# A change to a kernel

A Trainium2 kernel in Tile. Each change is traced through the code before it is run; then its result is given, and at the end why.

## The inputs

From the reference program:

~~~python
D_MODEL = 1024
BATCH = 1
SEQ = 256
DEPTH = 2
CHUNK = 64
N_A = DEPTH // 2
N_B = DEPTH - N_A
RET_HEADS = 4
RET_QK_DIM = D_MODEL // RET_HEADS
RET_V_DIM = 2 * D_MODEL // RET_HEADS
ROPE_BASE = 10000.0
FOX_HEADS = 16
FOX_HEAD_DIM = D_MODEL // FOX_HEADS
Q_BLOCK = 128
FORGET_BIAS = 3.0
D_FF = 2816
N_EXPERTS = 8
TOP_K = 2
D_FF_EXPERT = 3584
N_DENSE = (DEPTH + 1) // 2
N_MOE = DEPTH // 2
EPS = 1e-6
kernel_name = "yoco_retention_fox_moe_trunk"
_drawn_inputs = setup_inputs
def setup_inputs(seed: int = 0) -> dict:
    key = jax.random.key(seed)
    ks = jax.random.split(key, 32)
    D = D_MODEL
    f32 = jnp.float32
    def nrm(k, shape):
        return jax.random.normal(k, shape, f32)
    def w(k, shape, fan_in, scale=1.0):
        return nrm(k, shape) * (scale * fan_in ** -0.5)
    return {
        "x": nrm(ks[0], (BATCH, SEQ, D)),
        "c": nrm(ks[1], (BATCH, D)),
        "ada_w": w(ks[2], (DEPTH, D, 6 * D), D, 0.5),
        "ada_b": 0.02 * nrm(ks[3], (DEPTH, 6 * D)),
        "norm_g": 1.0 + 0.01 * nrm(ks[4], (DEPTH, 2, D)),
        "ret_w_in": w(ks[5], (N_A, D, 6 * D), D),
        "ret_w_o": w(ks[6], (N_A, 2 * D, D), 2 * D),
        "kv_ada_w": w(ks[7], (D, 2 * D), D, 0.5),
        "kv_ada_b": 0.02 * nrm(ks[8], (2 * D,)),
        "kv_norm_g": 1.0 + 0.01 * nrm(ks[9], (D,)),
        "fox_w_kv": w(ks[10], (D, 2 * D), D),
        "fox_w_f": w(ks[11], (D, FOX_HEADS), D),
        "fox_b_f": FORGET_BIAS + 0.1 * nrm(ks[12], (FOX_HEADS,)),
        "fox_w_qg": w(ks[13], (N_B, D, 2 * D), D),
        "fox_w_o": w(ks[14], (N_B, D, D), D),
        "ffn_w_gate": w(ks[15], (N_DENSE, D, D_FF), D),
        "ffn_w_up": w(ks[16], (N_DENSE, D, D_FF), D),
        "ffn_w_down": w(ks[17], (N_DENSE, D_FF, D), D_FF),
        "router_w": w(ks[18], (N_MOE, D, N_EXPERTS), D),
        "router_b": 0.01 * nrm(ks[19], (N_MOE, N_EXPERTS)),
        "moe_w_gate": w(ks[20], (N_MOE, N_EXPERTS, D, D_FF_EXPERT), D),
        "moe_w_up": w(ks[21], (N_MOE, N_EXPERTS, D, D_FF_EXPERT), D),
        "moe_w_down": w(ks[22], (N_MOE, N_EXPERTS, D_FF_EXPERT, D), D_FF_EXPERT),
        "final_ada_w": w(ks[23], (D, 2 * D), D, 0.5),
        "final_ada_b": 0.02 * nrm(ks[24], (2 * D,)),
        "final_norm_g": 1.0 + 0.01 * nrm(ks[25], (D,)),
    }
def setup_inputs(seed=0):
    import zlib
    import numpy as np
    out = dict(_drawn_inputs(seed))
    spreads = {}
    factors = {'norm_g': 4.051,
     'kv_ada_b': 7.619,
     'kv_norm_g': 8.0,
     'fox_w_f': 3.667,
     'fox_b_f': 8.0,
     'router_b': 4.41,
     'final_norm_g': 34.59,
     'final_ada_b': 2.995}
    for name, (base, spread) in spreads.items():
        noise = np.random.default_rng([zlib.crc32(name.encode()), seed]).standard_normal(out[name].shape)
        drawn = base * np.exp(spread * noise) if base else spread * noise
        out[name] = __import__('jax').numpy.asarray(drawn.astype(out[name].dtype))
    for name, factor in factors.items():
        out[name] = (out[name] * factor).astype(out[name].dtype)
    return out
~~~

## The kernel

This version passes the check below. Parts that the changes do not touch are left out, as marked.

~~~python
from contextlib import ExitStack
from functools import partial
import numpy as np
import concourse.bass as bass
import concourse.tile as tile
from concourse import mybir
from concourse._compat import with_exitstack
F32 = mybir.dt.float32
F32R = mybir.dt.float32r
I32 = mybir.dt.int32
AF = mybir.ActivationFunctionType
OP = mybir.AluOpType
AX = mybir.AxisListType
PSUM = bass.MemoryType.PSUM
D, S, KT, TT = 1024, 256, 8, 2
EPS = 1e-6
RH, CHUNK = 4, 64
FH = 16
DFF, NE, DFE = 2816, 8, 3584
NEG = -1e30
def constants():
    f = np.float32
# ... lines 23 to 41 left out
def trunk(ctx: ExitStack, tc: tile.TileContext, x, c, ada_w, ada_b, norm_g, ret_w_in, ret_w_o,
# ... lines 43 to 46 left out
    mm, vec, act = nc.tensor.matmul, nc.vector, nc.scalar
    def pool(name, bufs=1, **kw):
        return tc.tile_pool(name=name, bufs=bufs, reuse_waits="tile", **kw)
    keep = ctx.enter_context(pool("keep"))
    ps = ctx.enter_context(pool("ps", space=PSUM))
    wp = ctx.enter_context(pool("wp"))
    BANKS = {"mm": 4, "at": 4}
    def bank(shape, name="pm", tag="mm"):
        return ps.tile(shape, F32, tag=tag, bufs=BANKS[tag], name=name)
    def row_bcast(src, offset, n):
        return bass.AP(tensor=src.tensor, offset=src.offset + offset, ap=[[0, 128], [1, n]])
    def rearr(src, offset, pitch, kt, n):
        return bass.AP(tensor=src.tensor, offset=src.offset + offset,
                       ap=[[pitch, 128], [128 * pitch, kt], [1, n]])
    class Ring:
        def __init__(self, tag, dtype, n):
            self.tag, self.dtype, self.n = tag, dtype, 0
            self.base, self.more, self.phase = [(wp, n)], [], None
        def extend(self, p, n, phase):
            self.more, self.phase, self.n = [(p, n)], phase, 0
        def size(self, phase):
            return sum(k for _, k in self.slots(phase))
        def slots(self, phase):
            return (self.more if phase is not None and phase == self.phase else []) + self.base
        def tile(self, shape, phase=None):
            slots = self.slots(phase)
            i = self.n % sum(k for _, k in slots)
            self.n += 1
            for p, k in slots:
                if i < k:
                    return p.tile(shape, self.dtype, tag=self.tag, bufs=k, name=self.tag)
                i -= k
    NR, NW = 4, 6
    rawr, hir, lor = Ring("raw", F32, NR), Ring("whi", F32R, NW), Ring("wlo", F32R, NW)
    class Stream:
        def __init__(self):
            self.items, self.loaded, self.used, self.h = [], 0, 0, 0
            self.raws, self.made, self.spare = {}, [], 2
        def load(self, upto):
            while self.loaded < min(upto, len(self.items)):
                it = self.items[self.loaded]
                raw = rawr.tile(it["shape"], it.get("phase"))
                nc.sync.dma_start(raw, it["src"])
                self.raws[self.loaded] = raw
                self.loaded += 1
        def step(self, later):
# ... lines 93 to 107 left out
            hi = hir.tile(hs, it["phase"])
            act.copy(hi, part)
            lo = lor.tile(hs, it["phase"])
# ... lines 111 to 115 left out
        def done(self):
            del self.raws[self.used]
            self.used += 1
        def fill(self, spare, steps):
            later = []
            while self.used < len(self.items) and steps > 0:
                it = self.items[self.used]
                if "use" not in it and len(self.made) >= hir.size(it["phase"]) - spare:
                    break
                self.step(later)
                steps -= 1
            return later
        def half(self, steps=3):
            while not self.made:
                self.start()
            w = self.made.pop(0)
            later = self.fill(self.spare, steps)
            tick()
            for f in later:
                f()
            return w
        def start(self):
            later = []
            self.step(later)
            for f in later:
                f()
    stream = Stream()
    side, queue = [], []
    def tick():
        for g in side[::-1]:
            if next(g, "end") == "end":
                side.remove(g)
        if queue:
            g = queue.pop(0)
            if next(g, "end") != "end":
                side.append(g)
    def flush():
        while side or queue:
            tick()
    def split(hi, lo, src):
        act.copy(hi, src)
        vec.tensor_tensor(lo, src, hi.bitcast(F32), op=OP.subtract)
# ... lines 158 to 164 left out
    crow = xp.tile([8, 128], F32, name="crow")
    nc.sync.dma_start(crow, c.rearrange("b (k p) -> (b k) p", p=128))
    cm = keep.tile([128, 904], F32, name="cm")
    nc.sync.dma_start(cm[:, :256], misc[:, :256])
    ident, ones, tri, stri, iota = (cm[:, i * 128:(i + 1) * 128] for i in range(5))
    fmask, prio = cm[:, 640:896], cm[:, 896:904]
    xt = xp.tile([128, TT, D], F32, name="xt")
    nc.sync.dma_start(xt, x.rearrange("b (t p) d -> p (b t) d", p=128))
    invd = keep.tile([128, 1], F32, name="invd")
    vec.memset(invd, 1.0 / D)
    epsc = keep.tile([128, 1], F32, name="epsc")
    vec.memset(epsc, EPS)
    csil = keep.tile([128, KT], F32, name="csil")
    vcol = keep.tile([128, 152], F32, name="vcol")
    ng = lambda i: vcol[:, 112 + i * 8:120 + i * 8]
    kvg = vcol[:, 144:152]
    hT = np1.tile([128, KT, S], F32, name="hT")
    wf = keep.tile([128, KT, FH], F32, name="wf")
    bf = keep.tile([128, FH], F32, name="bf")
    rw = keep.tile([128, KT, NE], F32, name="rw")
    rb_ = keep.tile([NE, 1], F32, name="rb_")
    cols, rowp, early_rows = {}, [], []
    def ada_add(acc, raw, kt, kt0=0):
        if kt == kt0:
            vec.tensor_scalar(acc, raw[:, kt % 2, :], csil[:, kt:kt + 1], None, op0=OP.mult)
        else:
            vec.scalar_tensor_tensor(acc, raw[:, kt % 2, :], csil[:, kt:kt + 1], acc, op0=OP.mult, op1=OP.add)
    def ada_acc():
        return np1.tile([128, D], F32, tag="adaacc", bufs=4, name="adaacc")
    def ada_col(acc, key, bias):
# ... lines 195 to 199 left out
        t = keep.tile([128, 8], F32, name=f"ada_{key}")
# ... lines 201 to 204 left out
        vec.tensor_tensor(t, t, bias, op=OP.add)
        cols[key] = t
    def ada_row(acc, key, off, plus, times):
        t = keep.tile([128, D], F32, name=key)
        off_t = rowp[0].tile([128, D], F32, tag="rowb", name="rowb")
# ... lines 210 to 217 left out
        if times is not None:
            g = rowp[0].tile([128, D], F32, tag="rowb", name="rowg")
# ... lines 220 to 225 left out
    def col_sum(m, block, v, start, stop):
        if start and m % 4 == 0:
            pcs.append(bank([128, 4], name="pc", tag="at"))
        mm(pcs[m // 4][:, m % 4:m % 4 + 1], block, v, start=start and m % 4 == 0, stop=stop, skip_group_check=True)
    def first_items(name):
        src, off, pitch, _ = ada_src(0, name)
        acc = first[name] = ada_acc()
        on_pe = (0, 2) if name == "sh1" else ()
        def use(raw, kt):
            if kt in on_pe:
                for m in range(8):
                    col_sum(m, raw[:, kt % 2, m * 128:(m + 1) * 128], csil[:, kt:kt + 1], kt == on_pe[0], False)
                return
            if name == "sc1" or kt < KT - 2:
                ada_add(acc, raw, kt, 1 if 0 in on_pe else 0)
                return
            sl = slice(kt % 2 * 512, kt % 2 * 512 + 512)
            for k in range(2):
                vec.scalar_tensor_tensor(acc[:, sl], raw[:, k, sl], csil[:, KT - 2 + k:KT - 1 + k], acc[:, sl],
                                         op0=OP.mult, op1=OP.add)
        return [dict(src=rearr(src, off + s * 256 * pitch, pitch, 2, D), shape=[128, 2, D],
                     use=lambda raw, k, s=s: use(raw, 2 * s + k)) for s in range(4)]
    ADA = ("sh1", "sc1", "g1", "sh2", "sc2", "g2")
    def ada_src(l, name):
        i = ADA.index(name)
        return ada_w, l * D * 6 * D + i * D, 6 * D, vcol[:, l * 48 + i * 8:l * 48 + i * 8 + 8]
    kept = []
    def gap():
        if kept:
            g = kept.pop(0)
            next(g)
            next(g)
            queue.append(g)
            queue.extend(kept)
            kept.clear()
    def ada_items(src, offset, pitch, finish, keep_back=False, rows=False):
# ... lines 262 to 267 left out
                def late():
                    yield
                    yield
                    yield from finish(hold["acc"])
# ... lines 272 to 279 left out
    def ada_cols(l, name, keep_back=False):
        src, off, pitch, bias = ada_src(l, name)
        return ada_items(src, off, pitch, lambda acc: ada_col(acc, f"{name}_{l}", bias), keep_back)
    def kv_cols(i, key, keep_back=False):
        return ada_items(kv_ada_w, i * D, 2 * D,
                         lambda acc: ada_col(acc, key, vcol[:, 96 + i * 8:104 + i * 8]), keep_back)
    def rows(src, off, pitch, key, bias, plus, times):
        return ada_items(src, off, pitch, lambda acc: ada_row(acc, key, bias, plus, times), rows=True)
    def gain(key, g, name):
        t = keep.tile([128, KT], F32, name=name)
        vec.scalar_tensor_tensor(t, cols[key], 1.0, g, op0=OP.add, op1=OP.mult)
        return t
    K8, K4, K2 = ([128, KT, 256], "n"), ([128, 4, 512], "k"), ([128, 2, D], "n")
    def want(src, offset, pitch, kind, phase=None):
        shape, by = kind
        return [dict(src=rearr(src, offset, pitch, shape[1], shape[2]), shape=shape, by=by, phase=phase)]
    def want4(src, offset, pitch, phase=None):
        return sum((want(src, offset + hf * 512 * pitch, pitch, K4, phase) for hf in range(2)), [])
    def mixed(weights, others, lo, hi):
        res, done = [], 0
        for i, w in enumerate(weights):
            res.append(w)
            upto = min(len(others), max(0, -(-len(others) * (i + 1 - lo) // max(1, hi - lo))))
            res += others[done:upto]
            done = max(done, upto)
        return res + others[done:]
    NJ, EJ = DFF // 256, DFE // 512
# ... lines 307 to 346 left out
    def rsqrt(p, v, shape, name):
        iv = p.tile(shape, I32, name=name + "i", tag="rs_i", bufs=2)
        y = p.tile(shape, F32, name=name + "y", tag="rs_y", bufs=2)
        t = p.tile(shape, F32, name=name + "t", tag="rs_t", bufs=2)
        vec.tensor_scalar(iv, v.bitcast(I32), 1, None, op0=OP.logical_shift_right)
        vec.tensor_scalar(iv, iv, -1.0, 1597463007.0, op0=OP.mult, op1=OP.add)
        g = iv.bitcast(F32)
        for _ in range(3):
# ... lines 355 to 359 left out
    def newton(r, u, v):
        vec.reciprocal(r, v)
        vec.tensor_tensor(u, u, r, op=OP.mult)
        vec.tensor_tensor(u, u, r, op=OP.mult)
        vec.scalar_tensor_tensor(r, u, 1.5, r, op0=OP.add, op1=OP.mult)
    class Norm:
        def __init__(self, p):
            self.p, self.sq, self.n = p, [], 0
            self.st = bank([128, TT], name="st", tag="at")
            self.v = p.tile([128, TT], F32, name="nv")
        def square(self, kt):
            if kt == 0:
                act.activation(self.v[:, 0:1], epsc, AF.Sqrt)
            sq = self.p.tile([128, S], F32, tag="mt", bufs=8, name="sq")
            act.activation(sq, hT[:, kt, :], AF.Square)
            self.sq.append(sq)
        def sum(self, upto=KT):
            while self.n < min(upto, len(self.sq)):
                for t in range(TT):
                    mm(self.st[:, t:t + 1], self.sq[self.n][:, t * 128:(t + 1) * 128], invd,
                       start=(self.n == 0 and t == 0), stop=(self.n == KT - 1), skip_group_check=True)
                self.n += 1
        def finish(self, fillers=(gap, gap)):
# ... lines 383 to 387 left out
            r = p.tile([128, TT], F32, name="nr")
            u = p.tile([128, TT], F32, name="nu")
            vec.tensor_scalar(u, self.st, EPS, -0.5, op0=OP.add, op1=OP.mult)
            newton(r, u, v)
            dg = p.tile([128, TT, 128], F32, name="dg")
# ... lines 393 to 397 left out
        def modulate(self, g, sh, hi, lo=None):
            ts = []
            for kt in range(KT):
                t = self.p.tile([128, S], F32, tag="mt", bufs=8, name="mt")
# ... lines 402 to 411 left out
    def run(gen):
        for _ in gen:
            pass
    PASSES = ((0, 0), (1, 0), (0, 1))
    def proj_b(dst, xs, first=False):
        if first:
            w = [stream.half(), stream.half()]
# ... lines 419 to 430 left out
    def proj_a(dsts, w, xs, kt0, nk, first, last):
        for t, dst in enumerate(dsts):
            for k in range(nk):
                for i, (a, b) in enumerate(PASSES):
                    mm(dst, xs[b][:, kt0 + k, t * 128:t * 128 + 128], w[a][:, k, :],
                       start=(first and k == 0 and i == 0), stop=(last and k == nk - 1 and i == 2))
    def proj_a4(dsts, xs):
        for i in range(4):
            proj_a(dsts, stream.half(), xs, i * 2, 2, i == 0, i == 3)
# ... lines 440 to 455 left out
    def accs():
        return [bank([128, 2, S], name=f"acc{i}") for i in range(4)]
    vrow = xp.tile([128, 2, 128], F32, name="vrow")
# ... lines 459 to 467 left out
    for kt in range(0, KT, 2):
        px = bank([128, 2, S], name="px")
# ... lines 470 to 477 left out
    for _ in range(4):
# ... lines 479 to 484 left out
    for _ in range(5):
# ... lines 486 to 490 left out
    for _ in range(4):
# ... lines 492 to 494 left out
    with ExitStack() as st:
        rp = st.enter_context(rpool("rp"))
        ah = rp.tile([128, KT, S], F32R, name="ah")
        al = rp.tile([128, KT, S], F32R, name="al")
        sh = keep.tile([128, KT], F32, name="ada_sh1_0")
# ... lines 500 to 513 left out
        rot = rp.tile([128, 2, S], F32, name="rot")
# ... lines 515 to 517 left out
        def rotary(name, first=False):
            pq = bank([128, 2, S], name="pq")
            proj_b(pq, xs, first)
            t1 = rp.tile([128, 2, S], F32, tag="rt1", name="rt1")
            t2 = rp.tile([128, 2, S], F32, tag="rt2", name="rt2")
            q = rp.tile([128, 2, S], F32, tag=name, bufs=2, name=name)
            vec.tensor_tensor(t1, pq, rot[:, None, 0, :].to_broadcast([128, 2, S]), op=OP.mult)
            vec.tensor_tensor(t2, pq, rot[:, None, 1, :].to_broadcast([128, 2, S]), op=OP.mult)
            vec.tensor_tensor(q[:, 0, :], t1[:, 0, :], t2[:, 1, :], op=OP.subtract)
            vec.tensor_tensor(q[:, 1, :], t1[:, 1, :], t2[:, 0, :], op=OP.add)
            return q
        def token_major(name, fn):
            dst = [bank([128, 512], name="pa") for _ in range(TT)]
            proj_a4(dst, xs)
            o = rp.tile([128, TT, 512], F32, tag=name, bufs=2, name=name)
            for t in range(TT):
                act.activation(o[:, t, :], dst[t], fn)
            return o
        def mix(h, q, k, v, sg, dec):
# ... lines 537 to 541 left out
            sd = rp.tile([128, 384], F32, tag="sd", bufs=1, name="sd")
# ... lines 543 to 549 left out
            mv = rp.tile([128, TT, 2], F32, tag="mv", bufs=2, name="mv")
            for t in range(TT):
                bs = rp.tile([128, 6], F32, tag="bs", bufs=2, name="bs")
                vec.bn_stats(bs, po[t])
                vec.bn_aggr(mv[:, t, :], bs)
            var = rp.tile([128, TT], F32, tag="var", bufs=2, name="var")
# ... lines 556 to 564 left out
            zh = rp.tile([128, 4, S], F32R, tag="zh", bufs=3, name="zh")
            zl = rp.tile([128, 4, S], F32R, tag="zl", bufs=3, name="zl")
# ... lines 567 to 575 left out
        for h in range(RH):
# ... lines 577 to 582 left out
            dec = rp.tile([128, 384], F32, tag="dec", bufs=2, name="dec")
# ... lines 584 to 598 left out
    with ExitStack() as st:
        fp = st.enter_context(rpool("fp"))
        mh = fp.tile([128, KT, S], F32R, name="mh")
        ml = fp.tile([128, KT, S], F32R, name="ml")
# ... lines 603 to 606 left out
        for j in range(NJ + 1):
            if j < NJ:
                pg = bank([128, 2, S], name="pg", tag="at")
                proj_b(pg, xs, j == 0)
                hd = fp.tile([128, 2, S], F32, tag="hd", bufs=2, name="hd")
# ... lines 612 to 615 left out
                hh = fp.tile([128, 2, S], F32R, tag="hh", bufs=2, name="hh")
                hl = fp.tile([128, 2, S], F32R, tag="hl", bufs=2, name="hl")
# ... lines 618 to 626 left out
    with ExitStack() as st:
        xp2 = st.enter_context(rpool("xp2"))
        kh = xp2.tile([128, KT, S], F32R, tag="kh", name="kh")
        kl = xp2.tile([128, KT, S], F32R, tag="kl", name="kl")
        qh = xp2.tile([128, KT, S], F32R, name="qh")
        ql = xp2.tile([128, KT, S], F32R, name="ql")
# ... lines 633 to 638 left out
        Ft = xp2.tile(S3, F32, name="Ft")
        Fh = xp2.tile([FH, 384], F32R, name="Fh")
        Fl = xp2.tile([FH, 384], F32R, name="Fl")
        nsel = xp2.tile([FH, FH], F32R, name="nsel")
        wfh = xp2.tile([128, KT, FH], F32R, name="wfh")
        wfl = xp2.tile([128, KT, FH], F32R, name="wfl")
        def forget():
# ... lines 646 to 650 left out
            fT = xp2.tile([128, S], F32, tag="fz2", bufs=2, name="fT")[0:FH, :]
# ... lines 652 to 657 left out
            fz, fa, fe, fu, fl, fr = (xp2.tile(S3, F32, name=n) for n in ("fz", "fa", "fe", "fu", "fl", "fr"))
# ... lines 659 to 677 left out
            yield
            pF = bank(S3, name="pF", tag="at")
            mm(pF[:, 0, :], tri, fz[:, 0, :], start=True, stop=True)
            mm(pF[:, 1, :], ones, fz[:, 0, :], start=True, stop=False)
# ... lines 682 to 684 left out
            yield
            pFT = bank([FH, 384], name="pFT", tag="at")
            for i, t in enumerate((0, 0, 1)):
                nc.tensor.transpose(pFT[:, i * 128:(i + 1) * 128], Ft[:, t, :], ident)
            split(Fh, Fl, pFT)
            yield
        def early():
            yield from norm.modulate(Gq, cols["sh1_1"], qh, ql)
        kT = xp2.tile([128, KT, S], F32, name="fkT")
        def keys(j):
            pk = bank([128, 2, S], name="pk")
            proj_b(pk, kv, j == 0)
            act.copy(kT[:, 2 * j:2 * j + 2, :], pk)
        def queries(j):
            pk = bank([128, 2, S], name="pk")
            proj_b(pk, xs)
            q = xp2.tile([128, 2, S], F32, tag="fqT", bufs=2, name="fqT")
            act.activation(q, pk, AF.Copy, scale=0.125)
            return q
        def inverse(sg):
            yield
            for n in range(4):
                part = sg[:, n * 128:(n + 1) * 128]
                vec.tensor_scalar(part, part, 1.0, None, op0=OP.add)
                vec.reciprocal(part, part)
                yield
        def out_gates(j):
            pk = bank([128, 2, S], name="pk")
            proj_b(pk, xs)
            sg = xp2.tile([128, 2, S], F32, tag="fsg", bufs=2, name="fsg")
            act.activation(sg, pk, AF.Exp, scale=-1.0)
            sgs[j] = sg
            side.append(inverse(sg.rearrange("p k n -> p (k n)")))
        def values(n):
            dst = [bank([128, 512], name="pv2") for _ in range(TT)]
            proj_a4(dst, kv)
            for t in range(TT):
                act.copy(vv[:, t, n * 512:(n + 1) * 512], dst[t])
        sgs, os_ = {}, {}
        def head(h, q):
# ... lines 725 to 727 left out
            sel = nsel[:, h:h + 1].to_broadcast([FH, 128])
            pS = bank([128, 384], name="pS", tag="at")
            mm(pS, sel, Fh, start=True, stop=False, skip_group_check=True)
            mm(pS, sel, Fl, start=False, stop=False, skip_group_check=True)
            for t, sl in enumerate((slice(0, 128), slice(128, 384))):
                mm(pS[:, sl], q[b0:b0 + 64, i, t * 128:t * 128 + 128], kT[b0:b0 + 64, kt, 0:t * 128 + 128],
                   start=False, stop=True, skip_group_check=True)
            dm = xp2.tile([128, 384], F32, tag="dm", bufs=4, name="dm")
# ... lines 736 to 739 left out
            mx = xp2.tile([128, 2], F32, tag="mx", bufs=4, name="mx")
            vec.tensor_reduce(mx[:, 0:1], dm[:, 0:128], axis=AX.X, op=OP.max, negate=True)
            vec.tensor_reduce(mx[:, 1:2], dm[:, 128:384], axis=AX.X, op=OP.max, negate=True)
            sm = xp2.tile([128, 2], F32, tag="sm", bufs=4, name="sm")
# ... lines 744 to 749 left out
            yield
            pT = bank([128, 384], name="pT", tag="at")
            for b in range(3):
                nc.tensor.transpose(pT[:, b * 128:(b + 1) * 128], dm[:, b * 128:(b + 1) * 128], ident)
            pts = xp2.tile([128, 384], F32, tag="pts", bufs=2, name="pts")
            act.copy(pts, pT)
            yield
            if h % 2 == 0:
                os_[h // 2] = bank([128, S], name="oT", tag="at")
            oT = os_[h // 2]
            vs = slice(h * 64, h * 64 + 64)
# ... lines 761 to 763 left out
            if h % 2:
                z = xp2.tile([128, S], F32, tag="fz2", bufs=2, name="fz2")
                vec.tensor_tensor(z, oT, sgs[j][:, i, :], op=OP.mult)
                act.copy(fzh[:, h // 2, :], z)
                yield
                vec.tensor_tensor(fzl[:, h // 2, :], z, fzh[:, h // 2, :].bitcast(F32), op=OP.subtract)
            yield
        side.append(early())
        keys(0)
        split(wfh, wfl, wf)
        keys(1)
        keys(2)
        side.append(forget())
        keys(3)
        vv = xp2.tile([128, TT, D], F32, name="vv")
        values(0)
        values(1)
        fzh = xp2.tile([128, KT, S], F32R, tag="kh", name="fzh")
        fzl = xp2.tile([128, KT, S], F32R, tag="kl", name="fzl")
# ... lines 783 to 787 left out
        for j in range(4):
# ... lines 789 to 791 left out
            out_acc(acc, (fzh[:, 2 * j:2 * j + 2, :], fzl[:, 2 * j:2 * j + 2, :]), 2, j == 0, j == 3,
                    cols.get("g1_1"), norm)
    mo = ctx.enter_context(rpool("mo"))
    wp2 = ctx.enter_context(rpool("wp2"))
    rawr.extend(wp2, 5, "moe")
    mth = mo.tile([128, TT, D], F32R, name="mth")
    mtl = mo.tile([128, TT, D], F32R, name="mtl")
    htok = mo.tile([128, TT, D], F32, name="htok")
    gates = mo.tile([128, TT, NE], F32, name="gates")
    posm = mo.tile([128, TT, NE], F32, name="posm")
    flag = mo.tile([128, 1], I32, name="flag")
    stream.load(stream.used + rawr.size("moe"))
    with ExitStack() as st:
        rt = st.enter_context(rpool("rt"))
        strir, onesr = (rt.tile([128, 128], F32R, name=n) for n in ("strir", "onesr"))
        act.copy(strir, stri)
        act.copy(onesr, ones)
        phts = []
        def turn_h(t):
            for n in range(2):
                pm = bank([128, 4, 128], name="pht")
                for k in range(4):
                    nc.tensor.transpose(pm[:, k, :], hT[:, n * 4 + k, t * 128:(t + 1) * 128], ident)
                phts.append((htok[:, t, n * 512:(n + 1) * 512], pm.rearrange("p k n -> p (k n)")))
        norm.finish([partial(turn_h, 0), partial(turn_h, 1)])
        for dst, src in phts[:2]:
            act.copy(dst, src)
        m32 = rt.tile([128, KT, S], F32, name="m32")
        run(norm.modulate(gain("sc2_1", ng(3), "G11"), cols["sh2_1"], m32))
        for dst, src in phts[2:]:
            act.copy(dst, src)
        pl = bank([NE, S], name="pl", tag="at")
        for kt in range(KT):
            mm(pl, rw[:, kt, :], m32[:, kt, :], start=(kt == 0), stop=(kt == KT - 1))
        for f in stream.fill(0, 1):
            f()
        lgT = rt.tile([NE, S], F32, name="lgT")
        act.activation(lgT, pl, AF.Identity, bias=rb_)
        pms = []
        for t in range(TT):
            for n in range(2):
# ... lines 833 to 835 left out
                pm = pm.rearrange("p k n -> p (k n)")
                sl = slice(n * 512, (n + 1) * 512)
                act.copy(mth[:, t, sl], pm)
                pms.append((mtl[:, t, sl], pm, mth[:, t, sl].bitcast(F32)))
        sh3 = [128, TT, NE]
        b8 = lambda a: a[:, :, None].to_broadcast(sh3)
        lg = bank(sh3, name="lg", tag="at")
        for t in range(TT):
            nc.tensor.transpose(lg[:, t, :], lgT[:, t * 128:(t + 1) * 128], ident[0:NE, 0:NE])
        prb = prio[:, None, :].to_broadcast(sh3)
        def top(src, name):
            m = mo.tile([128, TT], F32, name=name + "m")
            vec.tensor_reduce(m, src, axis=AX.X, op=OP.max)
            eq = rt.tile(sh3, F32, name=name + "e")
            vec.tensor_tensor(eq, src, b8(m), op=OP.is_equal)
            vec.tensor_tensor(eq, eq, prb, op=OP.mult)
            pm_ = rt.tile([128, TT], F32, name=name + "p")
            vec.tensor_reduce(pm_, eq, axis=AX.X, op=OP.max)
            oh = mo.tile(sh3, F32, name=name + "o")
            vec.tensor_tensor(oh, eq, b8(pm_), op=OP.is_equal)
            return m, oh
        m1, oh1 = top(lg, "t1")
        lg2 = rt.tile(sh3, F32, name="lg2")
        vec.scalar_tensor_tensor(lg2, oh1, -3e38, lg, op0=OP.mult, op1=OP.add)
        m2, oh2 = top(lg2, "t2")
        sel = rt.tile(sh3, F32R, name="sel")
        vec.tensor_tensor(sel, oh1, oh2, op=OP.add)
        for o, pm, hi in pms[:2]:
            vec.tensor_tensor(o, pm, hi, op=OP.subtract)
        pc = bank([128, 3, NE], name="pcum", tag="at")
        mm(pc[:, 0, :], strir, sel[:, 0, :], start=True, stop=True)
        mm(pc[:, 1, :], onesr, sel[:, 0, :], start=True, stop=False)
        mm(pc[:, 1, :], strir, sel[:, 1, :], start=False, stop=True)
        mm(pc[:, 2, :], onesr, sel[:, 0, :], start=True, stop=False)
        mm(pc[:, 2, :], onesr, sel[:, 1, :], start=False, stop=True)
        vec.scalar_tensor_tensor(posm, pc[:, 0:2, :], 1.0, sel.bitcast(F32), op0=OP.add, op1=OP.mult)
        vec.tensor_scalar(posm, posm, -1.0, None, op0=OP.add)
        P0 = mo.tile([128, TT, 128], F32R, name="P0")
        for t in range(TT):
            vec.tensor_scalar(P0[:, t, :], iota, posm[:, t, 0:1], None, op0=OP.is_equal)
        for o, pm, hi in pms[2:]:
            vec.tensor_tensor(o, pm, hi, op=OP.subtract)
        for f in stream.fill(0, 4):
            f()
        cmax = rt.tile([128, 1], F32, name="cmax")
        vec.tensor_reduce(cmax, pc[:, 2, :], axis=AX.X, op=OP.max)
        vec.tensor_scalar(cmax, cmax, 128.0, None, op0=OP.is_gt)
        vec.tensor_copy(flag, cmax)
    def weigh():
        e2, g1 = (mo.tile([128, TT], F32, name=n) for n in ("e2", "g1"))
        vec.tensor_tensor(e2, m2, m1, op=OP.subtract)
        yield
        act.activation(e2, e2, AF.Exp)
        yield
        vec.tensor_scalar(g1, e2, 1.0, None, op0=OP.add)
        vec.reciprocal(g1, g1)
        vec.tensor_tensor(e2, e2, g1, op=OP.mult)
        t8 = mo.tile(sh3, F32, name="t8")
        vec.tensor_tensor(t8, oh2, b8(e2), op=OP.mult)
        vec.tensor_tensor(gates, oh1, b8(g1), op=OP.mult)
        vec.tensor_tensor(gates, gates, t8, op=OP.add)
        yield
    p1.close()
    g2row = cols["g2row"]
    with ExitStack() as st:
        ep = st.enter_context(pool("ep"))
        gh = ep.tile([128, TT, NE], F32R, name="gh")
        gl = ep.tile([128, TT, NE], F32R, name="gl")
        idr = ep.tile([128, 128], F32R, name="idr")
        act.copy(idr, ident)
        ex = {}
        def gather(e, P=None):
            if P is None:
                P = ep.tile([128, TT, 128], F32R, tag="P", bufs=1, name="P")
                for t in range(TT):
                    vec.tensor_scalar(P[:, t, :], iota, posm[:, t, e:e + 1], None, op0=OP.is_equal)
                yield
            xe = [ep.tile([128, KT, 128], F32R, tag=nm, bufs=2, name=nm) for nm in ("xeh", "xel")]
            ex[e] = d = {"x": xe}
            for i, (src, dst) in enumerate(zip((mth, mtl), xe)):
                for n in range(2):
                    px = bank([128, 4, 128], name="pxe", tag="at")
                    for k in range(4):
                        kt = n * 4 + k
                        for t in range(TT):
                            mm(px[:, k, :], src[:, t, kt * 128:(kt + 1) * 128], P[:, t, :],
                               start=(t == 0), stop=(t == 1))
                    act.copy(dst[:, n * 4:n * 4 + 4, :], px)
                    yield
            if e == 0:
                yield from weigh()
                split(gh, gl, gates)
                yield
            pPT = bank([128, S], name="pPT", tag="at")
            for t in range(TT):
                mm(pPT[:, t * 128:(t + 1) * 128], P[:, t, :], idr, start=True, stop=True)
            d["PT"] = ep.tile([128, S], F32R, tag="PT", bufs=2, name="PT")
            act.copy(d["PT"], pPT)
            yield
            pg = bank([128, 2, NE], name="pgs", tag="at")
            i = 0
            for t in range(TT):
                for g in (gh, gl):
                    mm(pg[:, 0, :], P[:, t, :], g[:, t, :], start=(i == 0), stop=(i == 3))
                    i += 1
            d["gs"] = ep.tile([128, 1], F32, tag="gs", bufs=2, name="gs")
            vec.tensor_copy(d["gs"], pg[:, 0, e:e + 1])
            yield
        def turn(e, j, hd, res):
            yield
            pT = bank([128, 4, 128], name="pTe", tag="at")
            for k in range(4):
                nc.tensor.transpose(pT[:, k, :], hd[:, k * 128:(k + 1) * 128], ident)
            hh = ep.tile([128, 4, 128], F32R, tag="ehh", bufs=2, name="ehh")
            hl = ep.tile([128, 4, 128], F32R, tag="ehl", bufs=2, name="ehl")
            split(hh, hl, pT)
            res += [hh, hl]
        yd = []
        def down(e, j, res):
            if j == 0:
                yd[:] = [bank([128, 512], name="yd", tag="at") for _ in range(2)]
            for hf in range(2):
                for n in range(2):
                    w = stream.half()
                    proj_a([yd[n]], w, res, hf * 2, 2, j == 0 and hf == 0, j == EJ - 1 and hf == 1)
            if j < EJ - 1:
                return
            yh = ep.tile([128, D], F32R, tag="yh", name="yh")
            yl = ep.tile([128, D], F32R, tag="yl", name="yl")
            ys = []
            for n in range(2):
                y = ep.tile([128, 512], F32, tag="y", bufs=2, name="y")
                vec.scalar_tensor_tensor(y, yd[n], ex[e]["gs"], g2row[:, n * 512:(n + 1) * 512],
                                         op0=OP.mult, op1=OP.mult)
                ys.append(y)
            for n, y in enumerate(ys):
                split(yh[:, n * 512:(n + 1) * 512], yl[:, n * 512:(n + 1) * 512], y)
            side.append(scatter(ex[e]["PT"], yh, yl))
        def scatter(PT, yh, yl):
            for n in range(2):
                sl = slice(n * 512, (n + 1) * 512)
                for t in range(TT):
                    yield
                    pz = bank([128, 512], name="psc", tag="at")
                    mm(pz, PT[:, t * 128:(t + 1) * 128], yh[:, sl], start=True, stop=False)
                    mm(pz, PT[:, t * 128:(t + 1) * 128], yl[:, sl], start=False, stop=True)
                    vec.tensor_tensor(htok[:, t, sl], htok[:, t, sl], pz, op=OP.add)
        g0 = gather(0, P0)
        for _ in range(4):
            next(g0)
        side.append(g0)
        todo = None
        for e in range(NE):
            for j in range(EJ):
                if j == EJ - 2 and e < NE - 1:
                    side.append(gather(e + 1))
                pgu = []
                last = e == NE - 1 and j == EJ - 1
                if last:
                    stream.spare = 5
                for _ in range(2):
                    pd = bank([128, 512], name="pgu")
                    proj_a4([pd], ex[e]["x"])
                    pgu.append(pd)
                    if len(pgu) == 1:
                        hd = ep.tile([128, 512], F32, tag="ehd", bufs=2, name="ehd")
# ... lines 1002 to 1004 left out
                if last:
                    side.append(turn(e, j, hd, res))
                if todo:
                    down(*todo)
                if not last:
                    side.append(turn(e, j, hd, res))
                todo = (e, j, res)
        flush()
# ... lines 1013 to 1016 left out
    with tc.If(rv > 0):
        overflow(tc, pool, bank, rawr, ident, iota, posm, gates, mth, mtl, htok, g2row, pick,
                 moe_w_gate, moe_w_up, moe_w_down)
    with ExitStack() as st:
        fn = st.enter_context(pool("fn"))
        ss, v, r, u = (fn.tile([128, TT], F32, name=n) for n in ("fss", "fv", "fr", "fu"))
        act.activation(v[:, 0:1], epsc, AF.Sqrt)
        os = []
        for t in range(TT):
            sq = fn.tile([128, D], F32, tag="fsq", bufs=2, name="fsq")
            act.activation(sq, htok[:, t, :], AF.Square, accum_out=ss[:, t:t + 1])
            o = fn.tile([128, D], F32, tag="fo", bufs=2, name="fo")
            vec.tensor_tensor(o, htok[:, t, :], cols["fscale"], op=OP.mult)
            os.append(o)
        act.activation(v, ss, AF.Sqrt, bias=epsc, scale=1.0 / D)
        vec.tensor_scalar(u, ss, -0.5 / D, -0.5 * EPS, op0=OP.mult, op1=OP.add)
        newton(r, u, v)
        for t, o in enumerate(os):
            for n in range(2):
                sl = slice(n * 512, (n + 1) * 512)
                vec.scalar_tensor_tensor(o[:, sl], o[:, sl], r[:, t:t + 1], cols["fshift"][:, sl],
                                         op0=OP.mult, op1=OP.add)
                nc.sync.dma_start(out[0, t * 128:(t + 1) * 128, sl], o[:, sl])
def overflow(tc, pool, bank, rawr, ident, iota, posm, gates, mth, mtl, htok, g2row, pick,
             moe_w_gate, moe_w_up, moe_w_down):
    nc = tc.nc
    mm, vec, act = nc.tensor.matmul, nc.vector, nc.scalar
    with ExitStack() as st:
        op = st.enter_context(pool("ov"))
        with tc.For_i(0, NE, 1) as e:
            pk = op.tile([128, NE], F32, name="o_pk")
            nc.sync.dma_start(pk, pick[bass.ds(e, 1), :, :].rearrange("o p e -> p (o e)"))
            pe = op.tile([128, TT], F32, name="o_pe")
            ge = op.tile([128, TT], F32, name="o_ge")
            sc = op.tile([128, TT, NE], F32, name="o_sc")
            for src, dst in ((posm, pe), (gates, ge)):
                vec.tensor_tensor(sc, src, pk[:, None, :].to_broadcast([128, TT, NE]), op=OP.mult)
                vec.tensor_reduce(dst, sc, axis=AX.X, op=OP.add)
            vec.tensor_scalar(pe, pe, -128.0, None, op0=OP.add)
            P = op.tile([128, TT, 128], F32, name="o_P")
            for t in range(TT):
                vec.tensor_scalar(P[:, t, :], iota, pe[:, t:t + 1], None, op0=OP.is_equal)
            pg = bank([128, 8], name="o_pg")
            for t in range(TT):
                mm(pg[:, 0:1], P[:, t, :], ge[:, t:t + 1], start=(t == 0), stop=(t == 1))
            gs = op.tile([128, 1], F32, name="o_gs")
            vec.tensor_copy(gs, pg[:, 0:1])
            PT = op.tile([128, S], F32, name="o_PT")
            pp = bank([128, S], name="o_pp")
            for t in range(TT):
                nc.tensor.transpose(pp[:, t * 128:(t + 1) * 128], P[:, t, :], ident)
            vec.tensor_copy(PT, pp)
            xe = op.tile([128, KT, 128], F32, name="o_xe")
            for n in range(2):
                px = bank([128, 4, 128], name="o_px")
                for k in range(4):
                    kt = n * 4 + k
                    i = 0
                    for t in range(TT):
                        for src in (mth, mtl):
                            mm(px[:, k, :], src[:, t, kt * 128:(kt + 1) * 128].bitcast(F32), P[:, t, :],
                               start=(i == 0), stop=(i == 3))
                            i += 1
                vec.tensor_copy(xe[:, n * 4:n * 4 + 4, :], px)
            y = op.tile([128, D], F32, name="o_y")
            vec.memset(y, 0.0)
            for j in range(DFE // 512):
                pgu = []
                for w_ in (moe_w_gate, moe_w_up):
                    pd = bank([128, 512], name="o_pd")
                    for hf in range(2):
                        w = rawr.tile([128, 4, 512])
# ... lines 1089 to 1091 left out
                        for k in range(4):
                            mm(pd, xe[:, hf * 4 + k, :], w[:, k, :], start=(hf == 0 and k == 0),
                               stop=(hf == 1 and k == 3))
                    pgu.append(pd)
                sg = op.tile([128, 512], F32, name="o_sg")
# ... lines 1097 to 1101 left out
                hT = op.tile([128, 4, 128], F32, name="o_hT")
                vec.tensor_copy(hT, pT)
                pd = [bank([128, 512], name="o_py") for _ in range(2)]
                for hf in range(2):
                    w = rawr.tile([128, 2, D])
                    nc.sync.dma_start(w, moe_w_down[0, bass.ds(e, 1), j * 512 + hf * 256:j * 512 + hf * 256 + 256, :]
                                      .rearrange("o (k p) n -> p (o k) n", p=128))
                    for n in range(2):
                        for k in range(2):
                            mm(pd[n], hT[:, hf * 2 + k, :], w[:, k, n * 512:(n + 1) * 512],
                               start=(hf == 0 and k == 0), stop=(hf == 1 and k == 1))
                for n in range(2):
                    sl = slice(n * 512, (n + 1) * 512)
# ... lines 1115 to 1122 left out
_INS = ["x", "c", "ada_w", "ada_b", "norm_g", "ret_w_in", "ret_w_o", "kv_ada_w", "kv_ada_b",
# ... lines 1124 to 1126 left out
def kernel(**inputs):
# ... lines 1128 to 1134 left out
    for name, a in data.items():
        a = np.ascontiguousarray(a)
        arrays[f"in_{name}_dram"] = a
        args.append(nc.dram_tensor(f"in_{name}_dram", a.shape, mybir.dt.from_np(a.dtype),
                                   kind="ExternalInput").ap())
    args.append(nc.dram_tensor("out_0_dram", (1, S, D), F32, kind="ExternalOutput").ap())
# ... lines 1141 to 1145 left out
~~~

## The check

Each version is built for the chip and then run in the instruction-level simulator with its race detector on. The run must end, and the outputs must be finite and agree with the reference within bounds. A version can fail by a data race, a semaphore race, a deadlock, NaN or inf, wrong values, a read of memory that it has not written, or a refusal by the build. The simulator fills memory that was never written with NaN and refuses most reads of bytes that still belong to an earlier tile. Tile gives a tile its slot at its first write; tiles of one tag take their slots in the order in which the code first writes them, while other ready work may be reordered; a deadlock over slots is found when the kernel is built. The race detector takes semaphore waits and drains, with what follows from them, as order. Queue order serves between TensorE's matmuls and transposes, except in the row-tile case below; on another engine it does not order a compute instruction's write after an earlier compute instruction's read, whatever the distance. It also counts as data races, when nothing orders them, two engines on one PSUM bank and 32-partition quadrant, reads included; two matmuls from different row tiles of one tiling mode into one bank and quadrant; and two Pool instructions in which different Q7 cores both read or both write the same 16 partitions, the cores being counted from each operand's start partition. A wait on an engine's compute instruction covers its earlier compute instructions. Most reads of SBUF or PSUM bytes last written under another tensor's name are refused, padding included.

## Change 1, to the kernel above

~~~diff
--- before.py
+++ after.py
@@ -793,7 +793,7 @@
                     cols.get("g1_1"), norm)
     mo = ctx.enter_context(rpool("mo"))
     wp2 = ctx.enter_context(rpool("wp2"))
-    rawr.extend(wp2, 5, "moe")
+    rawr.extend(wp2, 4, "moe")
     mth = mo.tile([128, TT, D], F32R, name="mth")
     mtl = mo.tile([128, TT, D], F32R, name="mtl")
     htok = mo.tile([128, TT, D], F32, name="htok")
@@ -870,9 +870,10 @@
         mm(pc[:, 2, :], onesr, sel[:, 1, :], start=False, stop=True)
         vec.scalar_tensor_tensor(posm, pc[:, 0:2, :], 1.0, sel.bitcast(F32), op0=OP.add, op1=OP.mult)
         vec.tensor_scalar(posm, posm, -1.0, None, op0=OP.add)
-        P0 = mo.tile([128, TT, 128], F32R, name="P0")
-        for t in range(TT):
-            vec.tensor_scalar(P0[:, t, :], iota, posm[:, t, 0:1], None, op0=OP.is_equal)
+        P0 = mo.tile([128, TT, 2, 128], F32R, tag="P", name="P")
+        for i in range(2):
+            for t in range(TT):
+                vec.tensor_scalar(P0[:, t, i, :], iota, posm[:, t, i:i + 1], None, op0=OP.is_equal)
         for o, pm, hi in pms[2:]:
             vec.tensor_tensor(o, pm, hi, op=OP.subtract)
         for f in stream.fill(0, 4):
@@ -899,48 +900,40 @@
     g2row = cols["g2row"]
     with ExitStack() as st:
         ep = st.enter_context(pool("ep"))
-        gh = ep.tile([128, TT, NE], F32R, name="gh")
-        gl = ep.tile([128, TT, NE], F32R, name="gl")
         idr = ep.tile([128, 128], F32R, name="idr")
         act.copy(idr, ident)
         ex = {}
         def gather(e, P=None):
+            pair = (e, e + 1)
             if P is None:
-                P = ep.tile([128, TT, 128], F32R, tag="P", bufs=1, name="P")
-                for t in range(TT):
-                    vec.tensor_scalar(P[:, t, :], iota, posm[:, t, e:e + 1], None, op0=OP.is_equal)
+                P = mo.tile([128, TT, 2, 128], F32R, tag="P", name="P")
+                for i in range(2):
+                    for t in range(TT):
+                        vec.tensor_scalar(P[:, t, i, :], iota, posm[:, t, e + i:e + i + 1], None, op0=OP.is_equal)
                 yield
-            xe = [ep.tile([128, KT, 128], F32R, tag=nm, bufs=2, name=nm) for nm in ("xeh", "xel")]
-            ex[e] = d = {"x": xe}
-            for i, (src, dst) in enumerate(zip((mth, mtl), xe)):
-                for n in range(2):
-                    px = bank([128, 4, 128], name="pxe", tag="at")
-                    for k in range(4):
-                        kt = n * 4 + k
+            xes = [[ep.tile([128, KT, 128], F32R, tag=nm, bufs=3, name=nm) for nm in ("xeh", "xel")] for _ in pair]
+            for i in range(2):
+                ex[e + i] = {"x": xes[i]}
+            for hl, src in enumerate((mth, mtl)):
+                for n in range(4):
+                    px = bank([128, 2, 2, 128], name="pxe", tag="at")
+                    for k in range(2):
+                        kt = n * 2 + k
                         for t in range(TT):
-                            mm(px[:, k, :], src[:, t, kt * 128:(kt + 1) * 128], P[:, t, :],
+                            mm(px[:, k], src[:, t, kt * 128:(kt + 1) * 128], P[:, t],
                                start=(t == 0), stop=(t == 1))
-                    act.copy(dst[:, n * 4:n * 4 + 4, :], px)
+                    for i in range(2):
+                        act.copy(xes[i][hl][:, n * 2:n * 2 + 2, :], px[:, :, i, :])
                     yield
             if e == 0:
                 yield from weigh()
-                split(gh, gl, gates)
+            for i in range(2):
+                pPT = bank([128, S], name="pPT", tag="at")
+                for t in range(TT):
+                    mm(pPT[:, t * 128:(t + 1) * 128], P[:, t, i, :], idr, start=True, stop=True)
+                PT = ex[e + i]["PT"] = ep.tile([128, S], F32R, tag="PT", bufs=3, name="PT")
+                act.copy(PT, pPT)
                 yield
-            pPT = bank([128, S], name="pPT", tag="at")
-            for t in range(TT):
-                mm(pPT[:, t * 128:(t + 1) * 128], P[:, t, :], idr, start=True, stop=True)
-            d["PT"] = ep.tile([128, S], F32R, tag="PT", bufs=2, name="PT")
-            act.copy(d["PT"], pPT)
-            yield
-            pg = bank([128, 2, NE], name="pgs", tag="at")
-            i = 0
-            for t in range(TT):
-                for g in (gh, gl):
-                    mm(pg[:, 0, :], P[:, t, :], g[:, t, :], start=(i == 0), stop=(i == 3))
-                    i += 1
-            d["gs"] = ep.tile([128, 1], F32, tag="gs", bufs=2, name="gs")
-            vec.tensor_copy(d["gs"], pg[:, 0, e:e + 1])
-            yield
         def turn(e, j, hd, res):
             yield
             pT = bank([128, 4, 128], name="pTe", tag="at")
@@ -965,13 +958,14 @@
             ys = []
             for n in range(2):
                 y = ep.tile([128, 512], F32, tag="y", bufs=2, name="y")
-                vec.scalar_tensor_tensor(y, yd[n], ex[e]["gs"], g2row[:, n * 512:(n + 1) * 512],
-                                         op0=OP.mult, op1=OP.mult)
+                vec.tensor_tensor(y, yd[n], g2row[:, n * 512:(n + 1) * 512], op=OP.mult)
                 ys.append(y)
             for n, y in enumerate(ys):
                 split(yh[:, n * 512:(n + 1) * 512], yl[:, n * 512:(n + 1) * 512], y)
-            side.append(scatter(ex[e]["PT"], yh, yl))
-        def scatter(PT, yh, yl):
+            side.append(scatter(e, yh, yl))
+        def scatter(e, yh, yl):
+            PT = ex[e]["PT"]
+            yield
             for n in range(2):
                 sl = slice(n * 512, (n + 1) * 512)
                 for t in range(TT):
@@ -979,15 +973,16 @@
                     pz = bank([128, 512], name="psc", tag="at")
                     mm(pz, PT[:, t * 128:(t + 1) * 128], yh[:, sl], start=True, stop=False)
                     mm(pz, PT[:, t * 128:(t + 1) * 128], yl[:, sl], start=False, stop=True)
-                    vec.tensor_tensor(htok[:, t, sl], htok[:, t, sl], pz, op=OP.add)
+                    vec.scalar_tensor_tensor(htok[:, t, sl], pz, gates[:, t, e:e + 1], htok[:, t, sl],
+                                             op0=OP.mult, op1=OP.add)
         g0 = gather(0, P0)
-        for _ in range(4):
+        for _ in range(8):
             next(g0)
         side.append(g0)
         todo = None
         for e in range(NE):
             for j in range(EJ):
-                if j == EJ - 2 and e < NE - 1:
+                if j == EJ - 3 and e % 2 and e < NE - 1:
                     side.append(gather(e + 1))
                 pgu = []
                 last = e == NE - 1 and j == EJ - 1
~~~

### Trace

1. The diff, in order.
- `rawr.extend(wp2, 4, "moe")`: one fewer raw slot (8192 bytes per partition) in `wp2`.
- `P0` becomes `[128, TT, 2, 128]` F32R, tag `"P"`, in `mo`, and holds experts 0 and 1.
- `gh`, `gl` and the `ep` copy of tag `P` go. `gather` handles the pair `(e, e + 1)`, with `P` from `mo`.
- `xeh`, `xel` and `PT` go from 2 to 3 buffers. `px` is `[128, 2, 2, 128]`, tag `at`. The `pgs` bank and `gs` go.
- `down` multiplies by `g2row` only. `scatter` takes `e`, looks up `PT` after starting, has one more yield, and applies `gates[:, t, e:e + 1]`.
- `g0` gets 8 `next` calls. Later gathers start at `j == EJ - 3` on odd `e`.
- Left out and touching this: `step`, the definition of `rpool`, and the three lines that fill `hd` and `res`. Nothing is guessed about them.

2. Raw ring: does 8 instead of 9 slots break loading? `size` sums `slots`, so `stream.load(stream.used + rawr.size("moe"))` moves to 8 as well. `extend` sets `n = 0`; picks 0 to 3 are `wp2`, 4 to 7 are `wp`, then it repeats. If 4 items are already loaded in the base slots, 4 more loads land in the 4 new slots. If 3 are loaded, 5 loads take 4 new slots and the free base slot. Count and ring agree. `overflow` calls `rawr.tile` without a phase and uses base slots only, as the code's `slots(None)` gives.

3. P0 values. For `i=0,t=0` the column is `posm[:, 0, 0:1]`; for `i=1,t=1` it is `posm[:, 1, 1:2]`. All four `[128,128]` blocks are written before any reader. A token not selected has `posm = -1`, matching no `iota` value. Both experts get their 0/1 selection matrices.

4. Gather matmul shapes. `px[:, k]` is `[128, 2, 128]`, so 256 columns; `P[:, t]` is `[128, 2, 128]`. The stationary is 128 by 128. The tile is 2·2·128·4 = 2048 bytes, one bank. Could the second `start` damage the first group? By the PSUM page of the Trainium skill it clears bits, not data, over the bank. `k=0` has finished both `t` by then, and `k=1` writes columns 256 to 511. Each group stands whole.

5. Coverage. `n=0` gives kt 0,1; `n=2` gives 4,5; `n=3` gives 6,7. `px[:, :, i, :]` and `xes[i][hl][:, n*2:n*2+2, :]` are both `[128, 2, 128]`. All 8 kt slices of `xeh` are filled, then all of `xel`. ACT may read PSUM and write SBUF.

6. Is `x` complete before its first consumer? With `P` given, the first yield is skipped; yields number 2·4 = 8, and `range(8)` reaches the eighth, so experts 0 and 1 are both full. Later gathers need 1 + 8 + 2 = 11 ticks. They start at e odd, j=4, and three rounds of 8 gate/up halves plus 4 down halves give 36 ticks. Experts 2, 4 and 6 find `ex[e]["x"]` traced in time.

7. Slots of `xeh`/`xel`, three deep. Experts 0,1 take 0,1; experts 2,3 take 2,0; experts 4,5 take 1,2; experts 6,7 take 0,1. At e=1, j=4 expert 0 has already had its last `proj_a4` at e=0, j=6, so slot 0 can be released while slot 1 is read. At e=3, j=4 slots 1 and 2 held experts 1 and 2, both finished. At e=5, slots 0 and 1 held experts 3 and 4, also finished. First writes follow `i=0` then `i=1`, the code's order. There is no slot cycle.

8. `P` in `mo`, assuming the pool's default single slot. Gather(2)'s write must follow the last reader of `P0`. That is the second `pPT`, issued within a few ticks of expert 0 (3 from `weigh`, 2 from the pair). It precedes e=1, j=4 by dozens of ticks, and it needs nothing from the new `P`. The same gap exists for gathers 4 and 6.

9. `PT`: the transposition reads `P[:, t, i, :]`, giving slot rows and token columns. Expert 3 reuses expert 0's slot. Expert 0's `down` ends in e=1, j=0, and its scatter needs about 6 ticks, long before gather(2) reaches its `PT`. The late lookup `ex[e]["PT"]` is safe because the entry exists and is never replaced. The single-buffered `yh`/`yl` are next written a whole expert later, after the scatter.

10. PSUM banks. `yd` holds two of four `at` banks; `pxe`, `pPT`, `pTe` and `psc` share the rest. Each is evacuated in the same tick that writes it, ahead of the next tile's first write, and `turn` supplies `res` before the following `down`. The removed `pgs` frees pressure. The extra yield only delays a scatter by one tick, and `flush()` drains the final one.

11. Do the gates still enter once? `down` gives y·g2row; `scatter` computes `pz * gates[:, t, e] + htok`. Rows of `pz` are tokens, as are rows of `gates`, so the per-partition scalar is the right one. A token has at most one slot per expert, so scaling after the permutation equals scaling before. Tokens past position 127 give zero here and are handled by `overflow`, which still reads `gates`.

12. Are `gates` written first? `yield from weigh()` remains for e=0 and runs before expert 0's scatter. `t8`, `oh1`, `m1` live in `mo`. The removed `split(gh, gl, gates)` had no other reader printed.

13. Operand legality. In `scatter`, `pz` is the only PSUM tensor, with `htok` and the scalar in SBUF at partition 0. In `down`, `yd[n]` is PSUM and `g2row` SBUF. The Trainium skill's PSUM page allows one PSUM tensor input to a VectorE instruction; both comply.

14. SBUF in bytes, expert phase. `mo` +1024; `wp2` −8192; `ep` +8192 (xe), +1024 (PT), −1024 (P), −128 (gh, gl), and two `gs` slots at 32 each, −64. Net +832. Visible total: raw 65536, whi/wlo 49152 (taking 4096 halves), `mo` 27104, `ep` 52736 (512 + 24576 + 3072 + 8192 + 8192 + 4096 + 4096), `keep` about 18048 including three 4096-byte rows. The sum is near 212576 against 224 − 16 = 208 KiB = 212992 from the SBUF page. It fits by a few hundred bytes, though left-out `keep` tiles cannot be counted exactly. The router phase drops by 7168.

15. Weighing: slots, readiness, algebra, banks and operands each close. The riskiest new access is expert 3's write into expert 0's `xeh`/`xel` slot, closed by `j == EJ - 3 and e % 2` placing it after expert 0's last read. The remaining doubt is the thin SBUF margin, which no printed line turns into a refusal. The forecast is a pass.

Verdict before the run: it passes the check (chance of passing: 82 in 100).

### Result

The version passed the check. It also gave the right result on a Trainium2 chip.

## Why change 1 passed

A near version deadlocked:

~~~text
DeadlockException: Deadlock detected!
Tile y_7948 (needed by I-7949, InstTensorTensor from kernel.py::961) is waiting for a slot of tag 'y' (without tag= or offset=, a tile's tag is its name) of pool 'ep' (bufs=1); all of that tag's slots are held by y_7946.
Tile raw_7986 (needed by I-7987, InstDMACopy from kernel.py::89) is waiting for a slot of tag 'raw' (without tag= or offset=, a tile's tag is its name) of pool 'wp' (bufs=4); all of that tag's slots are held by raw_7776, raw_7799, raw_7830, raw_7855.
If the tiles on a line above must be live at the same time, raise bufs= for their tag or give some of them another tag.
  line 1136, in kernel: with _tile.TileContext(nc) as tc:
~~~

From that version to this one:

~~~diff
--- before.py
+++ after.py
@@ -871,5 +871,5 @@
         vec.scalar_tensor_tensor(posm, pc[:, 0:2, :], 1.0, sel.bitcast(F32), op0=OP.add, op1=OP.mult)
         vec.tensor_scalar(posm, posm, -1.0, None, op0=OP.add)
-        P0 = mo.tile([128, TT, 2, 128], F32R, name="P0")
+        P0 = mo.tile([128, TT, 2, 128], F32R, tag="P", name="P")
         for i in range(2):
             for t in range(TT):
@@ -907,5 +907,5 @@
             pair = (e, e + 1)
             if P is None:
-                P = ep.tile([128, TT, 2, 128], F32R, tag="P", bufs=1, name="P")
+                P = mo.tile([128, TT, 2, 128], F32R, tag="P", name="P")
                 for i in range(2):
                     for t in range(TT):
@@ -958,5 +958,5 @@
             ys = []
             for n in range(2):
-                y = ep.tile([128, 512], F32, tag="y", bufs=1, name="y")
+                y = ep.tile([128, 512], F32, tag="y", bufs=2, name="y")
                 vec.tensor_tensor(y, yd[n], g2row[:, n * 512:(n + 1) * 512], op=OP.mult)
                 ys.append(y)
~~~

The change spends its SBUF on third `xeh`, `xel` and `PT` buffers, and the easiest place to economise wrongly was `down`. Its first loop writes both `y` tiles and collects them in `ys`. Only the second loop reads them, through `split`. With the engines kept in the written order by `tc.manual_schedule()`, both tiles are therefore live together, and `tag="y", bufs=2` gives each a slot.

The near version had `bufs=1`, and its message says `y_7948`, needed by an `InstTensorTensor`, waits for the only slot, held by `y_7946`. That instruction is likely the second trip of `vec.tensor_tensor(y, yd[n], g2row...)`. The subtraction that finishes with the first `y` comes later in the code, on the same Vector engine, and `tc.manual_schedule()` keeps that engine in the written order. The `raw` line, four weight tiles held, is likely a consequence: `down` cannot finish, so later weight loads get no slot. The deciding rule, that tiles live together need enough slots of their tag, comes from the message.

The other slots also hold. `EJ` is 7, so `j == EJ - 3 and e % 2` starts gather(2) at e=1, j=4. Expert 3 then reuses the `xeh`/`xel` slots that expert 0 last read at e=0, j=6. The algebra holds too: each `pz` row is a token, so multiplying by `gates[:, t, e:e + 1]` there weighs it once.

The trace in hindsight. The forecast rested mainly on steps 6, 7, 9 and 11, which recount correctly: 11 ticks needed against 36 available, 6 ticks for a scatter, and slot order 0,1 / 2,0 / 1,2 / 0,1. Step 14 counts 4096 bytes for `y`, so it uses two buffers, but no step asks whether both tiles are live at once. That is the place where the near version broke, so the trace closes only part of the risk. Step 14's visible sum of 212576 recounts, a few hundred bytes under about 208 KiB. Its half-tile size and its `keep` figure rest partly on left-out lines. The result settles that the build found space and that the single slot of `P` in `mo` causes no deadlock.

To carry over. When a change rebalances buffers around a loop that collects tiles in a list and reads them only in a second loop, count the tiles live between the loops against `bufs` of their tag, including tags whose count did not change.
